# Three-branch RWKV, SGU and convolution block with top-two expert mixture

A Trainium2 kernel in raw Bass, and a series of changes to it. Each change is traced through the code, then its result is given.

The tensor engine projects the input through a four-slot weight ring into two PSUM banks. The compute engines together form an RWKV, a gated-unit and a convolution branch, whose products are merged, mixed, added to the residual and normalised into `x1`. A router then ranks each token's two choices, and 32 expert passes, plus up to 15 more for experts with over 64 tokens, run as loops on the engines. In a pass the Pool queue gathers token rows into `xe`, the tensor engine multiplies by weights that SP loads into two sets, the scalar and vector engines read PSUM, and the scalar queue stores `y_e` to `y_dram`. Explicit semaphores, counted per pass, order all of this, and a final gather into `pair_y` feeds the second residual and normalisation.

## The inputs

The reference program's inputs, by name, type and shape:

~~~text
x: float32 [1, 512, 1024]
w_in_first: float32 [1024, 5792]
w_in_rest: float32 [0, 1024, 5824]
rwkv_mu: float32 [1, 1696]
rwkv_mu_vres: float32 [0, 32]
rwkv_w0: float32 [1, 512]
rwkv_w_up: float32 [1, 32, 512]
rwkv_a0: float32 [1, 512]
rwkv_a_up: float32 [1, 32, 512]
rwkv_g_up: float32 [1, 96, 512]
rwkv_v0: float32 [0, 512]
rwkv_v_up: float32 [0, 32, 512]
rwkv_k_k: float32 [1, 512]
rwkv_k_a: float32 [1, 512]
rwkv_r_k: float32 [1, 8, 64]
rwkv_gn_g: float32 [1, 512]
rwkv_gn_b: float32 [1, 512]
rwkv_w_o: float32 [1, 512, 1024]
sgu_ln_g: float32 [1, 256]
sgu_ln_b: float32 [1, 256]
sgu_w: float32 [1, 4, 128, 128]
sgu_b: float32 [1, 4, 128]
sgu_w_o: float32 [1, 256, 1024]
conv_dw: float32 [1, 31, 256]
conv_db: float32 [1, 256]
conv_ln_g: float32 [1, 256]
conv_ln_b: float32 [1, 256]
conv_w_o: float32 [1, 256, 1024]
w_out: float32 [1, 1024, 1024]
ln1_g: float32 [1, 1024]
ln1_b: float32 [1, 1024]
router_w: float32 [1024, 32]
router_b: float32 [32]
moe_w_gate: float32 [1, 32, 1024, 512]
moe_w_up: float32 [1, 32, 1024, 512]
moe_w_down: float32 [1, 32, 512, 1024]
ln2_g: float32 [1, 1024]
ln2_b: float32 [1, 1024]
~~~

## The kernel

This version passes the check below. Parts that the changes do not touch are left out, as marked.

~~~python
from contextlib import ExitStack
import numpy as np
import concourse.bass as bass
from concourse import mybir
F32 = mybir.dt.float32
I32 = mybir.dt.int32
U32 = mybir.dt.uint32
ALU = mybir.AluOpType
ACT = mybir.ActivationFunctionType
AX_X = mybir.AxisListType.X
ADD, SUB, MUL, MAX = ALU.add, ALU.subtract, ALU.mult, ALU.max
P = 128
T, D = 512, 1024
KT = D // P
TT = T // P
HD = 64
RW = 512
HP = RW // P
LORA_W, LORA_A, LORA_G = 32, 32, 96
SGU = 256
CONV, TAPS = 256, 31
OFF_WL = 3 * RW
OFF_GL = OFF_WL + LORA_W + LORA_A
OFF_SGU = OFF_GL + LORA_G
OFF_CONV = OFF_SGU + 2 * SGU
OFF_GATE = OFF_CONV + 2 * CONV
ALPHA = 2 ** 0.25
LN_EPS, GN_EPS = 1e-5, 64e-5
DECAY_SCALE = float(np.exp(-0.5))
N_EXP, GROUPS, TOPK, FE = 32, 4, 2, 512
PER_GROUP = N_EXP // GROUPS
SLOTS = 64
MORE = T * TOPK // SLOTS - 1
PASSES = N_EXP + MORE + 1
GU = KT * 2 * FE
WD = FE // P * D
CHUNK = 2 * 2 * FE
NCH = (GU + WD) // CHUNK
BIG = 1e30
MU, W0, A0, KK_, KA_, RK_, GNG, GNB, CDB, CLG, CLB, CDW = 0, 14, 18, 22, 26, 30, 34, 38, 42, 44, 46, 48
N_PAR = CDW + 2 * TAPS
CONSTS = {}
# ... lines 43 to 71 left out
TABLE = constant_table()
FILL = {"prep": 16, "turned": 2, "scores0": 4, "scores1": 4, "chain": 1, "y": 3, "mean": 3, "var": 0}
CHUNKS = T // HD
PER_PAIR = (3 * D // P // HP) * KT
FILL["var"] = PER_PAIR - sum(v * (CHUNKS - 1 if k == "chain" else 1) for k, v in FILL.items())
GATE_TILES = 3 * D // P
assert FILL["var"] >= 0
def column_tiles():
    tiles = [(OFF_CONV + P * i, P) for i in range(4)]
    tiles += [(OFF_SGU + SGU + P * i, P) for i in range(2)]
    tiles += [(OFF_SGU + P * i, P) for i in range(2)]
    tiles += [(OFF_WL, LORA_W + LORA_A), (OFF_GL, LORA_G)]
    g = 0
    for hp in range(HP):
        tiles += [(RW * n + P * hp, P) for n in range(3)]
        tiles += [(OFF_GATE + P * (g + i), P) for i in range(GATE_TILES // HP)]
        g += GATE_TILES // HP
    return tiles
TILES = column_tiles()
RING = 4
V_TILES = (4, 5)
def phase_after(tile):
    if tile < 4:
        return tile + 1
    if tile < 6:
        return 8
    return tile + 3
class Gates:
    def __init__(self):
        self.done = 0
    def step(self, n):
        first = self.done
        self.done += n
        return range(first, self.done)
def phase_of_gate(g):
    per = GATE_TILES // HP
    return 12 + (3 + per) * (g // per) + 3 + g % per
def tile_of_phase(ph):
    return ph if ph < 4 else (4 if ph < 8 else ph - 2)
def program(nc, x_tok, xT, w_in, par, table, lora, rows, sgu_b, sgu_wT, w_o, w_out, router_w, zeros, w_gu, w_down, out):
    with ExitStack() as ctx:
        def sb(name, shape, dt=F32):
            return ctx.enter_context(nc.sbuf_tensor(name, shape, dt))
        def sem(name):
            return ctx.enter_context(nc.semaphore(name))
        const = sb("const", [P, TABLE.shape[1]])
        par_sb = sb("par_sb", [P, N_PAR + 8])
        lora_sb = sb("lora_sb", [P, 2, RW])
        xT_sb = sb("xT_sb", [P, KT, T])
# ... lines 121 to 123 left out
        conv_out = sb("conv_out", [P, 2, T])
        rwkv_out = sb("rwkv_out", [P, HP, T])
        raw = sb("raw", [P, 2, T + 1])
        wl_al = sb("wl_al", [P, T])
        gl = sb("gl", [P, T])
        ARENA = 23700
        arena = sb("arena", [P, ARENA])
        proj = ctx.enter_context(nc.psum_tensor("proj", [P, 2, T], F32))
        bank = ctx.enter_context(nc.psum_tensor("bank", [P, 6, T], F32))
        def C(name):
            at, n = CONSTS[name]
            return const[:, at:at + n]
        def par_col(c):
            return par_sb[:, c:c + 1]
        CLG_S, GNG_S, EPS_CONV, EPS_GN = N_PAR, N_PAR + 2, N_PAR + 6, N_PAR + 7
        class Cut:
            def __init__(self, base):
                self.at = base
            def __call__(self, n, **split):
                v = arena[:, self.at:self.at + n]
                self.at += n
                assert self.at <= ARENA, self.at
                return v.rearrange(split["r"], **split["k"]) if split else v
# ... lines 147 to 149 left out
        PADDED = T + TAPS - 1
# ... lines 151 to 171 left out
        VZ = cut(8 * P, r="p (h j n) -> p h j n", k=dict(h=2, j=TT))
        BZ = cut(8 * P, r="p (h j c n) -> p h j c n", k=dict(h=2, j=TT, c=2))
        KZ = cut(8 * P, r="p (h j c n) -> p h j c n", k=dict(h=2, j=TT, c=2))
        rbT = cut(8 * P, r="p (h j n) -> p h j n", k=dict(h=2, j=TT))
        akrkT = cut(16 * P, r="p (h j n) -> p h j n", k=dict(h=2, j=TT))
        G = [[cut(4 * P, r="p (j n) -> p j n", k=dict(j=TT)) for _ in range(6)] for _ in range(2)]
# ... lines 178 to 212 left out
        def late(where, flat, n):
            at = place[where]
            place[where] += n
            return flat[:, at:at + n]
# ... lines 217 to 230 left out
        x1_dram = nc.dram_tensor("x1_rows", (T * 2, D // 2), F32).ap()
        y_dram = nc.dram_tensor("y_rows", (PASSES * SLOTS, D), F32).ap()
        s_const, s_par, s_x, s_small, s_lnrows, s_sgub = map(sem, ["const_in", "par_in", "xT_in", "sgu_par_in", "ln_rows_in", "sgu_bias_in"])
        s_win = [sem(f"ring_in{i}") for i in range(RING)]
        s_proj = sem("proj_done")
        s_projfree = sem("proj_read")
        s_rawfree = sem("raw_read")
        s_dve = sem("dve_seq")
# ... lines 239 to 254 left out
        s_sc, s_scev = sem("scores_psum"), sem("scores_out")
        s_dm, s_da, s_dd = sem("solve_psum"), sem("solve_out_act"), sem("solve_out_dve")
        s_init = sem("state_init")
        s_zero = sem("zeros_set")
        s_cm, s_ce = sem("chain_psum"), sem("chain_out")
        s_ymm, s_y, s_mu, s_yc, s_var, s_out = map(sem, ["y_psum", "y_out", "y_mean", "y_centred", "y_var", "pair_done"])
        s_wo, s_wout, s_xtok = map(sem, ["w_o_in", "w_out_in", "x_tok_in"])
        s_mm3, s_mread, s_m3, s_merged = map(sem, ["branches_psum", "branches_read", "products_ready", "merged_ready"])
        s_mx, s_pre = sem("mixed_psum"), sem("residual_added")
        s_x1, s_st = sem("x1_ready"), sem("stored")
        s_yfree = sem("ye_bank_free")
        s_begun, s_ypad = sem("gathers_begun"), sem("y_rows_zeroed")
        s_x1st, s_rw = sem("x1_stored"), sem("router_par_in")
        s_x1Tp, s_x1T, s_scp, s_score = map(sem, ["x1T_psum", "x1T_out", "scores_in_psum", "scores_ready"])
        s_chosen, s_rank, s_hot, s_tabp, s_tab, s_idxf = map(sem, ["chosen_ready", "rank_psum", "one_hots_ready", "table_psum", "tables_ready", "indices_float"])
        s_w = [[sem(f"w_in{b}_{c}") for c in range(NCH)] for b in range(2)]
        s_used = sem("w_used")
        s_idx, s_xe, s_xe0 = sem("index_ready"), sem("tokens_in"), sem("tokens_zeroed")
        s_xeTp, s_xeT, s_hp, s_silu, s_h, s_hTp, s_hT, s_yp, s_ye, s_yst = map(
            sem, ["xeT_psum", "xeT_out", "h_psum", "silu_ready", "h_ready", "hT_psum", "hT_out", "ye_psum", "ye_ready", "ye_stored"])
        s_pair, s_sum, s_sum2, s_x2 = [sem(f"pair_in{n}") for n in range(8)], sem("pairs_summed"), sem("residual2"), sem("x2_ready")
# ... lines 276 to 278 left out
        def _(sp):
            sp.dma_start(const[:, :], table).then_inc(s_const, 16)
            wv = w_in.rearrange("(k p) c -> p k c", p=P)
            for n, (c0, w) in enumerate(TILES):
                if n >= RING:
                    sp.wait_ge(s_proj, phase_after(n - RING))
                sp.dma_start(ring[:, n % RING, :, 0:w], wv[:, :, c0:c0 + w]).then_inc(s_win[n % RING], 16)
                if n == 0:
                    for k in range(0, KT, 4):
                        sp.dma_start(xT_sb[:, k:k + 4, :], xT[:, k:k + 4, :]).then_inc(s_x, 16)
            for q in range(N_EXP, PASSES):
                sp.dma_start(y_dram[q * SLOTS:(q + 1) * SLOTS, :], zeros).then_inc(s_ypad, 16)
            sp.wait_ge(s_proj, phase_after(len(TILES) - 1))
            sp.dma_start(x1, x_tok.rearrange("(c p) d -> p c d", p=P)).then_inc(s_xtok, 16)
            sp.dma_start(ln_rows, rows[:, 2 * SGU:2 * SGU + 4 * D].partition_broadcast(P).rearrange("p a (i d) -> p (a i) d", i=4)).then_inc(s_lnrows, 16)
            sp.wait_ge(s_dm, 24 * HP)
            sp.dma_start(wo_sb, w_o.rearrange("(k p) n -> p k n", p=P)).then_inc(s_wo, 16)
            sp.wait_ge(s_out, HP)
            sp.dma_start(rw_sb[:, :, :], router_w.rearrange("(k p) e -> p k e", p=P)).then_inc(s_rw, 16)
            sp.dma_start(rb_sb[:, :], rows[:, 2 * SGU + 4 * D:].partition_broadcast(P).rearrange("p a e -> p (a e)")).then_inc(s_rw, 16)
            sp.dma_start(wout_sb, w_out.rearrange("(k p) n -> p k n", p=P)).then_inc(s_wout, 16)
            def chunk_src(e, c):
                n = c * CHUNK
                return w_gu[e, :, n:n + CHUNK] if n < GU else w_down[e, :, n - GU:n - GU + CHUNK]
            def load(b, c, e):
                sp.dma_start(w_set[b][:, c * CHUNK:(c + 1) * CHUNK], chunk_src(e, c)).then_inc(s_w[b][c], 16)
            sp.wait_ge(s_m3, KT)
            for c in range(NCH):
                load(0, c, 0)
            for c in range(TT):
                sp.wait_ge(s_x1, c + 1)
                sp.dma_start(x1_dram.rearrange("(t h) d -> t (h d)", h=2)[c * P:(c + 1) * P, :], x1[:, c, :]).then_inc(s_x1st, 16)
            sp.wait_ge(s_mx, 2 * TT)
            for c in range(NCH):
                load(1, c, 1)
            with sp.Fori(1, N_EXP // 2) as i:
                for b in range(2):
                    for c in range(NCH):
                        sp.wait_ge(s_used, i * (2 * NCH) + (b - 2) * NCH + c + 1)
                        e = sp.snap(i * 2 + b, min_val=0, max_val=N_EXP - 1)
                        n = c * CHUNK
                        src = w_gu[bass.ds(e, 1), :, n:n + CHUNK] if n < GU else w_down[bass.ds(e, 1), :, n - GU:n - GU + CHUNK]
                        sp.dma_start(w_set[b][:, n:n + CHUNK], src.rearrange("a p n -> (a p) n")).then_inc(s_w[b][c], 16)
            sp.wait_ge(s_tab, 3)
            more = sp.value_load(more_i[0:1, 0:1], min_val=0, max_val=MORE)
            with sp.If(more > 0):
                with sp.Fori(0, more) as i:
                    e = sp.value_load(more_exp[0:1, bass.ds(i, 1)], min_val=0, max_val=N_EXP - 1)
                    for c in range(NCH):
                        sp.wait_ge(s_used, i * NCH + (N_EXP - 1) * NCH + c + 1)
                        n = c * CHUNK
                        src = w_gu[bass.ds(e, 1), :, n:n + CHUNK] if n < GU else w_down[bass.ds(e, 1), :, n - GU:n - GU + CHUNK]
                        sp.dma_start(w_set[0][:, n:n + CHUNK], src.rearrange("a p n -> (a p) n")).then_inc(s_w[0][c], 16)
            for c in range(TT):
                sp.wait_ge(s_x2, c + 1)
                sp.dma_start(out[c * P:(c + 1) * P, :], x1[:, c, :]).then_inc(s_st, 16)
            sp.wait_ge(s_st, 16 * TT)
        @block.gpsimd
        def _(pool):
            pool.dma_start(sgu_w, sgu_wT).then_inc(s_small, 16)
            pool.dma_start(sgu_ln, rows[:, 0:2 * SGU].partition_broadcast(P).rearrange("p a (i d) -> p (a i) d", i=2)).then_inc(s_small, 16)
            for g in range(4):
                pool.dma_start(sgu_bias[HD * (g % 2):HD * (g % 2) + HD, g // 2, :],
                               sgu_b[g:g + 1, :].partition_broadcast(HD).rearrange("p a q -> p (a q)")).then_inc(s_sgub, 16)
            pool.memset(conv_in[:, :, 0:TAPS - 1], 0.0).then_inc(s_pads, 1)
            pool.memset(raw[:, :, 0:1], 0.0).then_inc(s_pads, 1)
# ... lines 345 to 349 left out
            for z in (VZ, BZ, KZ):
                pool.memset(z, 0.0).then_inc(s_zero, 1)
            for hp in range(HP):
                pool.wait_ge(s_ch, hp + 1)
                if hp:
# ... lines 355 to 359 left out
                pool.wait_ge(s_init, 2 * hp + 1)
                pool.tensor_copy(state[HD:P, :, :, :].rearrange("p c h n -> p (c h) n"),
                                 C("ident_twice")[HD:P, :].unsqueeze(1).broadcast_to([HD, 2 * CHUNKS, HD])).then_inc(s_init, 1)
            pool.wait_ge(s_init, 2 * HP)
            for m in range(KT):
                pool.wait_ge(s_m3, m + 1)
                pool.tensor_tensor(mtmp[:, 0, :], mtmp[:, 0, :], mtmp[:, 1, :], ADD).then_inc(s_pool, 1)
                pool.wait_ge(s_pool, m + 1)
                pool.tensor_tensor(merged[:, m, :], mtmp[:, 0, :], mtmp[:, 2, :], ADD).then_inc(s_merged, 1)
            pool.wait_ge(s_ypad, 16 * (PASSES - N_EXP))
            pool.wait_ge(s_mm3, KT)
            pool.wait_ge(s_merged, KT)
            pool.memset(xe, 0.0).then_inc(s_xe0, 1)
            pool.wait_ge(s_tab, 3)
            pool.wait_ge(s_xe0, 1)
            pool.wait_ge(s_x1st, 16 * TT)
            last_half_row, last_row = pool.to_reg(2 * T - 1), pool.to_reg(PASSES * SLOTS - 1)
            def gather(p):
                pool.tensor_copy(idx_now[:, 0:1], idx_tab[:, bass.ds(p, 1)]).then_inc(s_idx, 1)
                pool.wait_ge(s_idx, p + 1)
                pool.sem_inc(s_begun, 1)
                pool.indirect_dma_start(xe, None, x1_dram, bass.IndirectOffsetOnAxis(ap=idx_now[:, 0:1], axis=0),
                                        bounds_check=last_half_row, oob_is_err=False).then_inc(s_xe, 16)
            gather(0)
            with pool.Fori(0, N_EXP) as i:
                pool.wait_ge(s_xe, i * 16 + 16)
                pool.wait_ge(s_xeTp, i + 1)
                gather(i + 1)
            more = pool.value_load(more_i[0:1, 0:1], min_val=0, max_val=MORE)
            with pool.If(more > 0):
                with pool.Fori(0, more) as i:
                    pool.wait_ge(s_xe, i * 16 + 16 * (N_EXP + 1))
                    pool.wait_ge(s_xeTp, i + N_EXP + 1)
                    gather(i + N_EXP + 1)
            pool.wait_ge(s_xe, more * 16 + 16 * (N_EXP + 1))
            pool.wait_ge(s_yst, more * 32 + 32 * N_EXP)
            pool.sem_inc(s_begun, 1)
            for c in range(TT):
                for k in range(TOPK):
                    n = TOPK * c + k
                    pool.indirect_dma_start(pair_y[:, n, :], None, y_dram,
                                            bass.IndirectOffsetOnAxis(ap=pos_i[:, k * TT + c:k * TT + c + 1], axis=0),
                                            bounds_check=last_row, oob_is_err=False).then_inc(s_pair[n], 16)
        @block.scalar
        def _(act):
            act.dma_start(par_sb[:, 0:N_PAR], par).then_inc(s_par, 16)
            act.dma_start(lora_sb[:, :, :], lora).then_inc(s_par, 16)
            state_ = {"phase": 0, "raw": 0, "seq": 0}
            def take(out, func, rows_=P, **kw):
                ph = state_["phase"]
                act.wait_ge(s_proj, ph + 1)
                n = SGU if 4 <= ph < 8 else T
                act.activation(out, proj[0:rows_, ph % 2, 0:n], func, **kw).then_inc(s_projfree, 1)
                state_["phase"] += 1
            def take_raw(rows_=P):
                n = state_["raw"]
                if n == 0:
                    act.wait_ge(s_pads, 2)
                if n >= 2:
                    act.wait_ge(s_rawfree, n - 1)
                ph = state_["phase"]
                act.wait_ge(s_proj, ph + 1)
                act.activation(raw[0:rows_, n % 2, 1:T + 1], proj[0:rows_, ph % 2, :], ACT.Copy).then_inc(s_projfree, 1)
                state_["phase"] += 1
                state_["raw"] += 1
            for i in range(2):
# ... lines 426 to 449 left out
            def evac_gates(n):
                for mm in gate.step(n):
                    if mm % KT == KT - 1:
                        g = mm // KT
                        assert state_["phase"] == phase_of_gate(g)
                        take(gates[:, g, :], ACT.Sigmoid)
            for hp in range(HP):
# ... lines 457 to 481 left out
                def out(stage, dst, b, inc=True):
                    for g in range(2):
                        act.wait_ge(s_dm, 24 * hp + 2 * (stage - 1) + g + 1)
                        src = bank[:, 3 * g + b, :].rearrange("p (j n) -> p j n", j=TT)
                        for d, part in dst:
                            ins = act.activation(d(g), src[:, :, 0:part], ACT.Copy)
                        ins.then_inc(s_da, 1)
                out(1, [(lambda g: G[g][2], P)], 0)
                out(2, [(lambda g: G[g][0], P)], 0)
                for g in range(2):
                    act.wait_ge(s_dm, 24 * hp + 2 * 2 + g + 1)
                    act.activation(G[g][2], bank[:, 3 * g, :].rearrange("p (j n) -> p j n", j=TT), ACT.Copy)
                    act.activation(X0[:, g, :, HD:P], bank[:, 3 * g + 1, 0:TT * HD].rearrange("p (j n) -> p j n", j=TT),
                                   ACT.Copy).then_inc(s_da, 1)
                out(5, [(lambda g: G[g][1], P)], 0)
                for st in (6, 8, 10):
                    out(st, [(lambda g: G[g][2], P)], 1)
                out(12, [(lambda g: out2[:, g, :, :], P)], 1)
                evac_gates(FILL["chain"] * (CHUNKS - 1))
# ... lines 501 to 507 left out
            for c in range(TT):
                act.wait_ge(s_lnvar, c + 1)
                act.activation(ln_rs[:, c:c + 1], ln_rs[:, c:c + 1], ACT.Sqrt).then_inc(s_lnroot, 1)
                act.wait_ge(s_x1Tp, c + 1)
                b = 2 * (c % 2)
                act.activation(x1T[:, c % 2, :, :], bank[:, b:b + 2, :].rearrange("p b (k t) -> p (b k) t", k=4), ACT.Copy).then_inc(s_x1T, 1)
            act.wait_ge(s_scp, 1)
            act.activation(scores[:, :, :], bank[:, 4, 0:TT * N_EXP].rearrange("p (c e) -> p c e", c=TT), ACT.Sigmoid).then_inc(s_score, 1)
            act.wait_ge(s_tab, 3)
            act.sem_inc(s_yfree, 1)
            def one_pass(p):
                act.wait_ge(s_hp, p + 1)
                act.activation(h_silu, bank[:, 0, 0:FE // 2], ACT.Silu).then_inc(s_silu, 1)
                act.wait_ge(s_yp, p + 1)
                act.activation(y_e, bank[:, 1, :], ACT.Copy, scale=gate_tab[:, bass.ds(p, 1)]).then_inc(s_ye, 1)
                act.wait_ge(s_ye, p + 1)
                act.sem_inc(s_yfree, 1)
                dst = y_dram.rearrange("(q s) (h d) -> q h s d", s=SLOTS, h=2)
                for h in range(2):
                    act.dma_start(dst[bass.ds(p, 1), h, :, :].rearrange("q s d -> (q s) d"), y_e[SLOTS * h:SLOTS * h + SLOTS, :]).then_inc(s_yst, 16)
                act.wait_ge(s_yst, p * 32 + 32)
            with act.Fori(0, N_EXP) as i:
                one_pass(i)
            more = act.value_load(more_i[0:1, 0:1], min_val=0, max_val=MORE)
            with act.If(more > 0):
                with act.Fori(0, more) as i:
                    one_pass(i + N_EXP)
            for c in range(TT):
                act.wait_ge(s_lnvar2, c + 1)
                act.activation(ln_rs[:, c:c + 1], ln_rs[:, c:c + 1], ACT.Sqrt).then_inc(s_lnroot2, 1)
        @block.vector
        def _(dve):
            seq = {"n": 0, "raw": 0}
            def then(ins):
                seq["n"] += 1
                ins.then_inc(s_dve, 1)
                dve.wait_ge(s_dve, seq["n"])
# ... lines 545 to 549 left out
            dve.wait_ge(s_scaled, 1)
            dve.wait_ge(s_projfree, 4)
            dve.wait_ge(s_pads, 2)
            for i in range(2):
# ... lines 554 to 565 left out
            def shift(dst, mu, rows_=P, done=None):
                n = seq["raw"]
                seq["raw"] += 1
                ph = 10 + n if n < 2 else 12 + (3 + GATE_TILES // HP) * ((n - 2) // 3) + (n - 2) % 3
                dve.wait_ge(s_projfree, ph + 1)
                now, before = raw[0:rows_, n % 2, 1:T + 1], raw[0:rows_, n % 2, 0:T]
                then(dve.tensor_tensor(dst, before, now, SUB))
                dve.scalar_tensor_tensor(dst, dst, par_sb[0:rows_, MU + mu:MU + mu + 1], now, MUL, ADD).then_inc(s_rawfree, 1)
            dve.wait_ge(s_projfree, 8)
            for c in range(TT):
                ins = dve.bn_stats(sgu_stat[:, c, :], sgu_v[:, c, :])
# ... lines 577 to 604 left out
            dve.wait_ge(s_sgub, 64)
            dve.wait_ge(s_projfree, 10)
            for i in range(2):
                ins = dve.tensor_tensor(sgu_mix[:, i, :].rearrange("p (c q) -> p c q", c=TT),
# ... lines 609 to 616 left out
            for hp in range(HP):
# ... lines 618 to 665 left out
                    def mask(name, n=P):
                        at = CONSTS[name][0]
                        return const[:, at:at + n].unsqueeze(1).broadcast_to([P, TT, n])
# ... lines 669 to 677 left out
                def stage(n, f):
                    for g in range(2):
                        dve.wait_ge(s_dm, 24 * hp + 2 * (n - 1) + g + 1)
                        f(g, lambda b: bank[:, 3 * g + b, :].rearrange("p (j n) -> p j n", j=TT)).then_inc(s_dd, 1)
                def grow(g, b):
                    return dve.tensor_tensor(G[g][5], G[g][5], b(2), ADD)
                def grow_and_keep(g, b):
                    grow(g, b)
                    return dve.tensor_copy(G[g][1], b(1))
# ... lines 687 to 711 left out
            for m in range(KT):
                dve.wait_ge(s_mm3, m + 1)
                if m == 0:
                    dve.wait_ge(s_projfree, phase_of_gate(GATE_TILES - 1) + 1)
                if m:
                    dve.wait_ge(s_merged, m)
# ... lines 718 to 721 left out
            for c in range(TT):
# ... lines 723 to 738 left out
                then(dve.tensor_tensor(x1[:, c, :], x1[:, c, :], ln_rows[:, 0, :], MUL))
                dve.tensor_tensor(x1[:, c, :], x1[:, c, :], ln_rows[:, 1, :], ADD).then_inc(s_x1, 1)
            def bc(name, shape, n=None):
                v = C(name) if n is None else C(name)[:, 0:n]
                return v.unsqueeze(1).broadcast_to([P, shape, n or CONSTS[name][1]])
            NG = TT * GROUPS
# ... lines 745 to 772 left out
            KC = TOPK * TT
            hot_f = hot[:, :, :, :].rearrange("p k c e -> p (k c) e")
            work = rt[0].rearrange("p (n e) -> p n e", n=KC)
            GATE_, RANK, QUOT, EXP_, BASE, PASS_, POS, TMP, FLAG = range(2, 11)
            def picked(dst, row):
                then(dve.tensor_tensor(work, hot_f, row, MUL))
                then(dve.tensor_reduce(small[:, dst, :], work, AX_X, ADD))
# ... lines 780 to 795 left out
            EXTRA, INCL, FIRST, ZERO = range(4)
# ... lines 797 to 799 left out
            for n in range(2, T // SLOTS):
                dve.scalar_tensor_tensor(count[:, EXTRA, :], bank[:, 5, TT * N_EXP:(TT + 1) * N_EXP], float(SLOTS * n), count[:, EXTRA, :], ALU.is_gt, ADD).then_inc(s_dve, 1)
                dve.scalar_tensor_tensor(small[:, QUOT, :], small[:, RANK, :], float(SLOTS * n), small[:, QUOT, :], ALU.is_ge, ADD).then_inc(s_dve, 1)
                seq["n"] += 2
                dve.wait_ge(s_dve, seq["n"])
# ... lines 805 to 808 left out
            for q in range(0, 16, 4):
                then(dve.tensor_tensor(grid, count[:, INCL, :].unsqueeze(1).broadcast_to([P, 4, N_EXP]),
                                       C("iota")[:, q:q + 4].unsqueeze(2).broadcast_to([P, 4, N_EXP]), ALU.is_le))
                then(dve.tensor_reduce(more_f[:, q:q + 4], grid, AX_X, ADD))
            dve.tensor_scalar(more_exp[:, :], more_f[:, :], float(N_EXP - 1), None, ALU.min).then_inc(s_tab, 1)
            dve.tensor_copy(more_i[:, :], count[:, INCL, N_EXP - 1:N_EXP]).then_inc(s_tab, 1)
            picked(EXP_, bc("iota", KC, N_EXP))
            picked(BASE, count[:, FIRST, :].unsqueeze(1).broadcast_to([P, KC, N_EXP]))
# ... lines 817 to 834 left out
            then(dve.scalar_tensor_tensor(idx_f[:, :], tab[:, 1, :], 2.0, idx_f[:, :], MUL, ADD))
            dve.tensor_scalar(idx_tab[:, :], idx_f[:, :], C("half"), None, ADD).then_inc(s_tab, 1)
            def one_pass(p, tokens_only=False):
                dve.wait_ge(s_hp, p + 1)
                dve.wait_ge(s_silu, p + 1)
                dve.tensor_tensor(h_e, h_silu, bank[:, 0, FE // 2:FE], MUL).then_inc(s_h, 1)
                turned(p + 1)
                dve.wait_ge(s_hTp, p + 1)
                dve.tensor_copy(hT, bank[:, 3, 0:FE // 2].rearrange("p (c s) -> p c s", c=2)).then_inc(s_hT, 1)
            def turned(p):
                dve.wait_ge(s_xeTp, p + 1)
                dve.tensor_copy(xeT, bank[:, 2, :].rearrange("p (c s) -> p c s", c=4)).then_inc(s_xeT, 1)
# ... lines 847 to 853 left out
            for c in range(TT):
# ... lines 855 to 867 left out
                then(dve.tensor_tensor(x1[:, c, :], x1[:, c, :], ln_rows[:, 2, :], MUL))
                dve.tensor_tensor(x1[:, c, :], x1[:, c, :], ln_rows[:, 3, :], ADD).then_inc(s_x2, 1)
        @block.tensor
        def _(pe):
            st = {"phase": 0, "tile": 0}
            def open_phase():
                ph = st["phase"]
                st["phase"] += 1
                if ph >= 2:
                    pe.wait_ge(s_projfree, ph - 1)
                return ph % 2
            def tile_in():
                n = st["tile"]
                st["tile"] += 1
                pe.wait_ge(s_win[n % RING], 16 * (n // RING + 1))
                return n % RING
            def channels(w=P):
                slot, b = tile_in(), open_phase()
                for k in range(KT):
                    ins = pe.matmul(proj[0:w, b, :], ring[:, slot, k, 0:w], xT_sb[:, k, :], start=(k == 0), stop=(k == KT - 1))
                ins.then_inc(s_proj, 1)
# ... lines 889 to 924 left out
            def fill(n):
                for mm in gate.step(n):
                    k = mm % KT
                    if k == 0:
                        gate_at["slot"], gate_at["bank"] = tile_in(), open_phase()
                    ins = pe.matmul(proj[:, gate_at["bank"], :], ring[:, gate_at["slot"], k, :], xT_sb[:, k, :],
                                    start=(k == 0), stop=(k == KT - 1))
                    if k == KT - 1:
                        ins.then_inc(s_proj, 1)
            for hp in range(HP):
# ... lines 935 to 972 left out
                def stage(acts, dves, products):
                    for g in range(2):
                        if acts:
                            pe.wait_ge(s_da, 16 * hp + 2 * (acts - 1) + g + 1)
                        if dves:
                            pe.wait_ge(s_dd, 16 * hp + 2 * (dves - 1) + g + 1)
                        for b, terms, n in products(*G[g], g):
                            for j in range(TT):
                                for i, (lhsT, rhs) in enumerate(terms):
                                    ins = pe.matmul(bank[:, 3 * g + b, j * n:j * n + n], lhsT(j), rhs(j),
                                                    start=(i == 0), stop=(i == len(terms) - 1))
                        ins.then_inc(s_dm, 1)
                def of(t):
                    return lambda j: t[:, j, :]
# ... lines 987 to 1031 left out
                fill(FILL["var"])
            pe.wait_ge(s_out, HP)
            pe.wait_ge(s_wo, 16)
            for m in range(KT):
                if m >= 2:
                    pe.wait_ge(s_m3, m - 1)
                parts = [(0, rwkv_out, 0, 4), (1, sgu_out, 4, 2), (2, conv_out, 6, 2)]
                for n, src, k0, nk in parts:
                    for k in range(nk):
                        ins = pe.matmul(bank[:, 3 * (m % 2) + n, :], wo_sb[:, k0 + k, m * P:(m + 1) * P], src[:, k, :],
                                        start=(k == 0), stop=(k == nk - 1))
                ins.then_inc(s_mm3, 1)
            def mix(c):
                for i in range(2):
                    n = 2 * c + i
                    if n >= 2:
                        pe.wait_ge(s_pre, n - 1)
                    for k in range(KT):
                        if n == 0:
                            pe.wait_ge(s_merged, k + 1)
                        ins = pe.matmul(proj[:, n % 2, :], merged[:, k, c * P:(c + 1) * P], wout_sb[:, k, T * i:T * i + T],
                                        start=(k == 0), stop=(k == KT - 1))
                    ins.then_inc(s_mx, 1)
            def turn_x1(c):
                pe.wait_ge(s_x1, c + 1)
                if c >= 2:
                    pe.wait_ge(s_x1T, c - 1)
                for k in range(KT):
                    ins = pe.transpose(bank[:, 2 * (c % 2) + k // 4, P * (k % 4):P * (k % 4) + P], x1[:, c, k * P:(k + 1) * P], C("ident"))
                ins.then_inc(s_x1Tp, 1)
            def router(c):
                pe.wait_ge(s_x1T, c + 1)
                for k in range(KT):
                    ins = pe.matmul(bank[:, 4, c * N_EXP:(c + 1) * N_EXP], x1T[:, c % 2, k, :], rw_sb[:, k, :],
                                    start=(k == 0), stop=(k == KT - 1))
                if c == TT - 1:
                    ins.then_inc(s_scp, 1)
            pe.wait_ge(s_wout, 16)
            pe.wait_ge(s_projfree, st["phase"])
            mix(0)
            pe.wait_ge(s_m3, KT)
            pe.wait_ge(s_rw, 32)
            for c in range(TT):
                if c + 1 < TT:
                    mix(c + 1)
                turn_x1(c)
                if c:
                    router(c - 1)
            router(TT - 1)
            pe.wait_ge(s_chosen, 1)
            for c in range(TT):
                for n in range(c + 1):
                    pe.matmul(bank[:, 5, c * N_EXP:(c + 1) * N_EXP], C("earlier") if n == c else C("ones"), chosen[:, n, :],
                              start=(n == 0), stop=(n == c))
            for n in range(TT):
                ins = pe.matmul(bank[:, 5, TT * N_EXP:(TT + 1) * N_EXP], C("ones"), chosen[:, n, :], start=(n == 0), stop=(n == TT - 1))
            ins.then_inc(s_rank, 1)
            for n in range(TOPK * TT):
                pe.wait_ge(s_hot, n + 1)
                if n == 0:
                    pe.wait_ge(s_score, 1)
                ins = pe.matmul(bank[:, 4, 0:3 * PASSES], slot_hot[:, n, :], pass_hot[:, n, :, :], start=(n == 0), stop=(n == TOPK * TT - 1))
            ins.then_inc(s_tabp, 1)
            pe.wait_ge(s_tab, 3)
            def turn(p):
                pe.wait_ge(s_xe, p * 16 + 16)
                pe.wait_ge(s_xeT, p)
                for c in range(4):
                    ins = pe.transpose(bank[:, 2, c * P:(c + 1) * P], xe[:, c * P:(c + 1) * P], C("ident"))
                ins.then_inc(s_xeTp, 1)
            def one_pass(p, b, loads):
                pe.wait_ge(s_xeT, p + 1)
                gu = w_set[b][:, 0:GU].rearrange("p (k h i n) -> p k h i n", k=KT, h=2, i=2)
                for k in range(KT):
                    if k % 2 == 0:
                        pe.wait_ge(s_w[b][k // 2], loads)
                    for h in range(2):
                        ins = pe.matmul(bank[SLOTS * h:SLOTS * h + SLOTS, 0, :], xeT[:, k % 4, SLOTS * (k // 4):SLOTS * (k // 4) + SLOTS],
                                        gu[:, k, h, :, :], start=(k == 0), stop=(k == KT - 1))
                    if k == KT - 1:
                        ins.then_inc(s_hp, 1)
                    elif k % 2 == 1:
                        ins.then_inc(s_used, 1)
                turn(p + 1)
                pe.wait_ge(s_h, p + 1)
                for c in range(2):
                    ins = pe.transpose(bank[:, 3, c * P:(c + 1) * P], h_e[:, c * P:(c + 1) * P], C("ident"))
                ins.then_inc(s_hTp, 1)
                pe.sem_inc(s_used, 1)
                pe.wait_ge(s_hT, p + 1)
                pe.wait_ge(s_yfree, p + 1)
                wd = w_set[b][:, GU:].rearrange("p (f h n) -> p f h n", f=4, h=2)
                for f in range(4):
                    if f % 2 == 0:
                        pe.wait_ge(s_w[b][4 + f // 2], loads)
                    for h in range(2):
                        ins = pe.matmul(bank[SLOTS * h:SLOTS * h + SLOTS, 1, :], hT[:, f % 2, SLOTS * (f // 2):SLOTS * (f // 2) + SLOTS],
                                        wd[:, f, h, :], start=(f == 0), stop=(f == 3))
                    if f == 1:
                        ins.then_inc(s_used, 1)
                ins.then_inc(s_yp, 1)
                pe.wait_ge(s_yp, p + 1)
                pe.sem_inc(s_used, 1)
            turn(0)
            with pe.Fori(0, N_EXP // 2) as i:
# ... lines 1137 to 1142 left out
def tiles_of(v):
    return v.reshape(-1, P).T
def kernel(**inputs):
    import concourse.bacc as bacc
    from concourse.bass_utils import run_bass_kernel_spmd
    a = {k: np.asarray(v) for k, v in inputs.items()}
    mu = a["rwkv_mu"][0]
    cols = [tiles_of(mu[0:3 * RW])]
    for at, n in ((OFF_WL, LORA_W + LORA_A), (OFF_GL, LORA_G)):
        col = np.zeros((P, 1), np.float32)
        col[:n, 0] = mu[at:at + n]
        cols.append(col)
# ... lines 1155 to 1157 left out
    cols += [dw[:, P * i:P * i + P].T for i in range(2)]
    lora = np.zeros((P, 2, RW), np.float32)
    lora[0:LORA_W, 0] = a["rwkv_w_up"][0]
    lora[LORA_W:LORA_W + LORA_A, 0] = a["rwkv_a_up"][0]
    lora[0:LORA_G, 1] = a["rwkv_g_up"][0]
    arrays = {
        "x_tok": a["x"][0],
        "xT": a["x"][0].T.reshape(KT, P, T).transpose(1, 0, 2),
        "w_in": a["w_in_first"],
        "par": np.concatenate(cols, 1),
        "table": TABLE,
        "lora": lora,
        "rows": np.concatenate([a[n].reshape(-1) for n in ("sgu_ln_g", "sgu_ln_b", "ln1_g", "ln1_b", "ln2_g", "ln2_b", "router_b")])[None],
        "sgu_b": a["sgu_b"][0],
        "sgu_wT": a["sgu_w"][0].transpose(2, 0, 1),
        "w_o": np.concatenate([a["rwkv_w_o"][0], a["sgu_w_o"][0], a["conv_w_o"][0]], 0),
        "w_out": a["w_out"][0],
        "router_w": a["router_w"],
        "zeros": np.zeros((SLOTS, D), np.float32),
        "w_gu": np.stack([a[n][0].reshape(N_EXP, KT, P, 2, FE // 2) for n in ("moe_w_gate", "moe_w_up")], 4)
                  .transpose(0, 2, 1, 3, 4, 5).reshape(N_EXP, P, GU),
        "w_down": a["moe_w_down"][0].reshape(N_EXP, FE // P, P, D).transpose(0, 2, 1, 3).reshape(N_EXP, P, WD),
    }
    nc = bacc.Bacc("TRN2", target_bir_lowering=False, num_devices=1)
    aps = []
    for name, v in arrays.items():
        arrays[name] = v = np.ascontiguousarray(v)
        aps.append(nc.dram_tensor(name, v.shape, mybir.dt.from_np(v.dtype), kind="ExternalInput").ap())
    out = nc.dram_tensor("out", (T, D), F32, kind="ExternalOutput").ap()
    program(nc, *aps, out)
    r = run_bass_kernel_spmd(nc, [arrays], core_ids=[0])
    return r.results[0]["out"].reshape(1, T, D)
~~~

## The check

Each version is built for the chip and then run in the instruction-level simulator with its race detector on. The run must end, and the outputs must be finite and agree with the reference within bounds. A version can fail by a data race (a PSUM bank conflict among them), a semaphore race, a deadlock, NaN or inf, wrong values, a read of memory that it has not written, or a refusal by the build. The simulator fills memory that was never written with NaN and refuses most reads of bytes that still belong to an earlier tile.

## Change 1, to the kernel above

~~~diff
--- before.py
+++ after.py
@@ -519,9 +519,9 @@
                 act.wait_ge(s_hp, p + 1)
                 act.activation(h_silu, bank[:, 0, 0:FE // 2], ACT.Silu).then_inc(s_silu, 1)
                 act.wait_ge(s_yp, p + 1)
+                act.wait_ge(s_yst, p * 32)
                 act.activation(y_e, bank[:, 1, :], ACT.Copy, scale=gate_tab[:, bass.ds(p, 1)]).then_inc(s_ye, 1)
                 act.wait_ge(s_ye, p + 1)
-                act.sem_inc(s_yfree, 1)
                 dst = y_dram.rearrange("(q s) (h d) -> q h s d", s=SLOTS, h=2)
                 for h in range(2):
                     act.dma_start(dst[bass.ds(p, 1), h, :, :].rearrange("q s d -> (q s) d"), y_e[SLOTS * h:SLOTS * h + SLOTS, :]).then_inc(s_yst, 16)
~~~

The change adds a wait for `s_yst` at `p * 32` before the scalar engine writes `y_e`, and removes the `s_yfree` increment that followed that write in each pass. Two things are to be checked: whether `s_yfree` reaches the `p + 1` that the tensor engine's `one_pass` waits for in every pass, and whether `y_e` is rewritten only after the previous pass's stores have completed.

The tensor engine's pass p executes `pe.wait_ge(s_yfree, p + 1)` before its products into bank 1. `act.sem_inc(s_yfree, 1)` ahead of `act.Fori(0, N_EXP)` runs once and makes the count 1. The increment inside the scalar `one_pass`, one per pass, is the deleted line. Pass 0 needs 1 and proceeds; pass 1 needs 2 and finds 1.

For `y_e`, scalar pass p now waits for `s_yst` at `p * 32` before the write, and `act.wait_ge(s_yst, p * 32 + 32)` still ends each pass. Two stores of 16 make 32 per pass, so the previous stores have completed before a rewrite, and this place holds.

The halt comes in pass 1. The tensor engine stops before the products that post `s_yp` a second time. The scalar engine, in its own pass 1, waits for `s_yp` at 2, and past that wait its pass adds nothing to `s_yfree`. Vector, Pool and SP then wait on `s_hp`, `s_xeTp` and `s_used`, which only further tensor-engine work raises.

Verdict: it deadlocks.

Result: the version deadlocked.

~~~text
DeadlockException: Deadlock detected!
simulate(): machine quiescent with 5 timeline(s) still parked — deadlock:
  The program has branches, so an instruction said to be still to come may never run.
  Core 0: PE is stuck at I-4329 (EventSemaphore, just before kernel.py:1128): ye_bank_free (Sem177) is 1 and must be >= 2. Everything found on this core that adds to it has run; ACT I-916 (EventSemaphore, just after kernel.py:515) is the last in program order.
  Core 0: SP is stuck at I-4445 (FusedRegOps, just before kernel.py:321): w_used (Sem204) is 10 and must be >= 11. PE I-4246 (Matmult, kernel.py:1109) adds 1 on each pass of its loop, and PE is stuck in that loop at I-4329; 17 more instructions would add to it.
[cut]
~~~

## Change 2, to the kernel above

~~~diff
--- before.py
+++ after.py
@@ -262,7 +262,6 @@
         s_mm3, s_mread, s_m3, s_merged = map(sem, ["branches_psum", "branches_read", "products_ready", "merged_ready"])
         s_mx, s_pre = sem("mixed_psum"), sem("residual_added")
         s_x1, s_st = sem("x1_ready"), sem("stored")
-        s_yfree = sem("ye_bank_free")
         s_begun, s_ypad = sem("gathers_begun"), sem("y_rows_zeroed")
         s_x1st, s_rw = sem("x1_stored"), sem("router_par_in")
         s_x1Tp, s_x1T, s_scp, s_score = map(sem, ["x1T_psum", "x1T_out", "scores_in_psum", "scores_ready"])
@@ -286,16 +285,13 @@
                 if n == 0:
                     for k in range(0, KT, 4):
                         sp.dma_start(xT_sb[:, k:k + 4, :], xT[:, k:k + 4, :]).then_inc(s_x, 16)
-            for q in range(N_EXP, PASSES):
-                sp.dma_start(y_dram[q * SLOTS:(q + 1) * SLOTS, :], zeros).then_inc(s_ypad, 16)
             sp.wait_ge(s_proj, phase_after(len(TILES) - 1))
             sp.dma_start(x1, x_tok.rearrange("(c p) d -> p c d", p=P)).then_inc(s_xtok, 16)
             sp.dma_start(ln_rows, rows[:, 2 * SGU:2 * SGU + 4 * D].partition_broadcast(P).rearrange("p a (i d) -> p (a i) d", i=4)).then_inc(s_lnrows, 16)
-            sp.wait_ge(s_dm, 24 * HP)
-            sp.dma_start(wo_sb, w_o.rearrange("(k p) n -> p k n", p=P)).then_inc(s_wo, 16)
             sp.wait_ge(s_out, HP)
             sp.dma_start(rw_sb[:, :, :], router_w.rearrange("(k p) e -> p k e", p=P)).then_inc(s_rw, 16)
             sp.dma_start(rb_sb[:, :], rows[:, 2 * SGU + 4 * D:].partition_broadcast(P).rearrange("p a e -> p (a e)")).then_inc(s_rw, 16)
+            sp.dma_start(wo_sb, w_o.rearrange("(k p) n -> p k n", p=P)).then_inc(s_wo, 16)
             sp.dma_start(wout_sb, w_out.rearrange("(k p) n -> p k n", p=P)).then_inc(s_wout, 16)
             def chunk_src(e, c):
                 n = c * CHUNK
@@ -366,7 +362,6 @@
                 pool.tensor_tensor(mtmp[:, 0, :], mtmp[:, 0, :], mtmp[:, 1, :], ADD).then_inc(s_pool, 1)
                 pool.wait_ge(s_pool, m + 1)
                 pool.tensor_tensor(merged[:, m, :], mtmp[:, 0, :], mtmp[:, 2, :], ADD).then_inc(s_merged, 1)
-            pool.wait_ge(s_ypad, 16 * (PASSES - N_EXP))
             pool.wait_ge(s_mm3, KT)
             pool.wait_ge(s_merged, KT)
             pool.memset(xe, 0.0).then_inc(s_xe0, 1)
@@ -514,18 +509,16 @@
             act.wait_ge(s_scp, 1)
             act.activation(scores[:, :, :], bank[:, 4, 0:TT * N_EXP].rearrange("p (c e) -> p c e", c=TT), ACT.Sigmoid).then_inc(s_score, 1)
             act.wait_ge(s_tab, 3)
-            act.sem_inc(s_yfree, 1)
             def one_pass(p):
                 act.wait_ge(s_hp, p + 1)
                 act.activation(h_silu, bank[:, 0, 0:FE // 2], ACT.Silu).then_inc(s_silu, 1)
                 act.wait_ge(s_yp, p + 1)
+                act.wait_ge(s_yst, p * 32)
                 act.activation(y_e, bank[:, 1, :], ACT.Copy, scale=gate_tab[:, bass.ds(p, 1)]).then_inc(s_ye, 1)
                 act.wait_ge(s_ye, p + 1)
-                act.sem_inc(s_yfree, 1)
                 dst = y_dram.rearrange("(q s) (h d) -> q h s d", s=SLOTS, h=2)
                 for h in range(2):
                     act.dma_start(dst[bass.ds(p, 1), h, :, :].rearrange("q s d -> (q s) d"), y_e[SLOTS * h:SLOTS * h + SLOTS, :]).then_inc(s_yst, 16)
-                act.wait_ge(s_yst, p * 32 + 32)
             with act.Fori(0, N_EXP) as i:
                 one_pass(i)
             more = act.value_load(more_i[0:1, 0:1], min_val=0, max_val=MORE)
@@ -1101,6 +1094,7 @@
                 ins.then_inc(s_xeTp, 1)
             def one_pass(p, b, loads):
                 pe.wait_ge(s_xeT, p + 1)
+                pe.wait_ge(s_h, p)
                 gu = w_set[b][:, 0:GU].rearrange("p (k h i n) -> p k h i n", k=KT, h=2, i=2)
                 for k in range(KT):
                     if k % 2 == 0:
@@ -1119,7 +1113,7 @@
                 ins.then_inc(s_hTp, 1)
                 pe.sem_inc(s_used, 1)
                 pe.wait_ge(s_hT, p + 1)
-                pe.wait_ge(s_yfree, p + 1)
+                pe.wait_ge(s_ye, p)
                 wd = w_set[b][:, GU:].rearrange("p (f h n) -> p f h n", f=4, h=2)
                 for f in range(4):
                     if f % 2 == 0:
~~~

The change drops the zero-fill of `y_dram`, loads `wo_sb` after the `s_out` wait, moves the `s_yst` wait ahead of the `y_e` write, and replaces `s_yfree` with waits on `s_ye` and `s_h`. Two things are to be checked: whether every `y_dram` row gathered into `pair_y` is stored by some pass, and whether `s_ye` at `p` protects bank 1 until its previous contents are read.

Pass p stores `dst[bass.ds(p, 1), h, :, :]` for both h, so all 64 rows of that pass are written in full. The scalar engine runs passes 0 to 31 and then `more` others, taken from the last `INCL` count. For n from 2 to 7, `EXTRA` grows where an expert's count exceeds 64n, and `QUOT` where a choice's rank reaches 64n. A rank is below its expert's count, so a choice's quotient stays within that expert's extra passes. Gathered rows belong to passes that run, and Pool first waits for `s_yst` at 32 for each of them.

The activation that reads bank 1 in pass p - 1 raises `s_ye` to p, and `pe.wait_ge(s_ye, p)` precedes pass p's writes there. For p = 0 the earlier `x1` transposes were copied out under `s_x1T`, which `router` awaited. `s_h` at p likewise covers bank 0. `wo_sb` now loads once `s_out` counts every pair as done, a wait that the tensor engine itself makes before `s_wo`, so the later load cannot block it. `y_e` is rewritten at `s_yst` of 32p, the whole count issued so far; the Trainium skill's "DMA: Bandwidth & Descriptors" says a full count means landed data.

Verdict: it passes the check.

Result: the version passed the check.

## Change 3, on top of change 2

This one passes the check and is taken as given; later changes start from it.

~~~diff
--- before.py
+++ after.py
@@ -108,7 +108,7 @@
     return 12 + (3 + per) * (g // per) + 3 + g % per
 def tile_of_phase(ph):
     return ph if ph < 4 else (4 if ph < 8 else ph - 2)
-def program(nc, x_tok, xT, w_in, par, table, lora, rows, sgu_b, sgu_wT, w_o, w_out, router_w, zeros, w_gu, w_down, out):
+def program(nc, x_tok, xT, w_in, par, table, lora, rows, sgu_b, sgu_wT, w_o, w_out, router_w, w_gu, w_down, out):
     with ExitStack() as ctx:
         def sb(name, shape, dt=F32):
             return ctx.enter_context(nc.sbuf_tensor(name, shape, dt))
@@ -262,7 +262,7 @@
         s_mm3, s_mread, s_m3, s_merged = map(sem, ["branches_psum", "branches_read", "products_ready", "merged_ready"])
         s_mx, s_pre = sem("mixed_psum"), sem("residual_added")
         s_x1, s_st = sem("x1_ready"), sem("stored")
-        s_begun, s_ypad = sem("gathers_begun"), sem("y_rows_zeroed")
+        s_begun = sem("gathers_begun")
         s_x1st, s_rw = sem("x1_stored"), sem("router_par_in")
         s_x1Tp, s_x1T, s_scp, s_score = map(sem, ["x1T_psum", "x1T_out", "scores_in_psum", "scores_ready"])
         s_chosen, s_rank, s_hot, s_tabp, s_tab, s_idxf = map(sem, ["chosen_ready", "rank_psum", "one_hots_ready", "table_psum", "tables_ready", "indices_float"])
@@ -372,7 +372,7 @@
             def gather(p):
                 pool.tensor_copy(idx_now[:, 0:1], idx_tab[:, bass.ds(p, 1)]).then_inc(s_idx, 1)
                 pool.wait_ge(s_idx, p + 1)
-                pool.sem_inc(s_begun, 1)
+                pool.wait_ge(s_x1st, 16 * TT)
                 pool.indirect_dma_start(xe, None, x1_dram, bass.IndirectOffsetOnAxis(ap=idx_now[:, 0:1], axis=0),
                                         bounds_check=last_half_row, oob_is_err=False).then_inc(s_xe, 16)
             gather(0)
@@ -388,7 +388,7 @@
                     gather(i + N_EXP + 1)
             pool.wait_ge(s_xe, more * 16 + 16 * (N_EXP + 1))
             pool.wait_ge(s_yst, more * 32 + 32 * N_EXP)
-            pool.sem_inc(s_begun, 1)
+            pool.wait_ge(s_tab, 3)
             for c in range(TT):
                 for k in range(TOPK):
                     n = TOPK * c + k
@@ -1167,7 +1167,6 @@
         "w_o": np.concatenate([a["rwkv_w_o"][0], a["sgu_w_o"][0], a["conv_w_o"][0]], 0),
         "w_out": a["w_out"][0],
         "router_w": a["router_w"],
-        "zeros": np.zeros((SLOTS, D), np.float32),
         "w_gu": np.stack([a[n][0].reshape(N_EXP, KT, P, 2, FE // 2) for n in ("moe_w_gate", "moe_w_up")], 4)
                   .transpose(0, 2, 1, 3, 4, 5).reshape(N_EXP, P, GU),
         "w_down": a["moe_w_down"][0].reshape(N_EXP, FE // P, P, D).transpose(0, 2, 1, 3).reshape(N_EXP, P, WD),
~~~

## Change 4, on top of change 3

~~~diff
--- before.py
+++ after.py
@@ -372,7 +372,7 @@
             def gather(p):
                 pool.tensor_copy(idx_now[:, 0:1], idx_tab[:, bass.ds(p, 1)]).then_inc(s_idx, 1)
                 pool.wait_ge(s_idx, p + 1)
-                pool.wait_ge(s_x1st, 16 * TT)
+                pool.sem_inc(s_begun, 1)
                 pool.indirect_dma_start(xe, None, x1_dram, bass.IndirectOffsetOnAxis(ap=idx_now[:, 0:1], axis=0),
                                         bounds_check=last_half_row, oob_is_err=False).then_inc(s_xe, 16)
             gather(0)
@@ -388,7 +388,7 @@
                     gather(i + N_EXP + 1)
             pool.wait_ge(s_xe, more * 16 + 16 * (N_EXP + 1))
             pool.wait_ge(s_yst, more * 32 + 32 * N_EXP)
-            pool.wait_ge(s_tab, 3)
+            pool.sem_inc(s_begun, 1)
             for c in range(TT):
                 for k in range(TOPK):
                     n = TOPK * c + k
@@ -1034,7 +1034,9 @@
                         ins = pe.matmul(bank[:, 3 * (m % 2) + n, :], wo_sb[:, k0 + k, m * P:(m + 1) * P], src[:, k, :],
                                         start=(k == 0), stop=(k == nk - 1))
                 ins.then_inc(s_mm3, 1)
-            def mix(c):
+            pe.wait_ge(s_wout, 16)
+            pe.wait_ge(s_projfree, st["phase"])
+            for c in range(TT):
                 for i in range(2):
                     n = 2 * c + i
                     if n >= 2:
@@ -1045,13 +1047,6 @@
                         ins = pe.matmul(proj[:, n % 2, :], merged[:, k, c * P:(c + 1) * P], wout_sb[:, k, T * i:T * i + T],
                                         start=(k == 0), stop=(k == KT - 1))
                     ins.then_inc(s_mx, 1)
-            def turn_x1(c):
-                pe.wait_ge(s_x1, c + 1)
-                if c >= 2:
-                    pe.wait_ge(s_x1T, c - 1)
-                for k in range(KT):
-                    ins = pe.transpose(bank[:, 2 * (c % 2) + k // 4, P * (k % 4):P * (k % 4) + P], x1[:, c, k * P:(k + 1) * P], C("ident"))
-                ins.then_inc(s_x1Tp, 1)
             def router(c):
                 pe.wait_ge(s_x1T, c + 1)
                 for k in range(KT):
@@ -1059,15 +1054,15 @@
                                     start=(k == 0), stop=(k == KT - 1))
                 if c == TT - 1:
                     ins.then_inc(s_scp, 1)
-            pe.wait_ge(s_wout, 16)
-            pe.wait_ge(s_projfree, st["phase"])
-            mix(0)
             pe.wait_ge(s_m3, KT)
             pe.wait_ge(s_rw, 32)
             for c in range(TT):
-                if c + 1 < TT:
-                    mix(c + 1)
-                turn_x1(c)
+                pe.wait_ge(s_x1, c + 1)
+                if c >= 2:
+                    pe.wait_ge(s_x1T, c - 1)
+                for k in range(KT):
+                    ins = pe.transpose(bank[:, 2 * (c % 2) + k // 4, P * (k % 4):P * (k % 4) + P], x1[:, c, k * P:(k + 1) * P], C("ident"))
+                ins.then_inc(s_x1Tp, 1)
                 if c:
                     router(c - 1)
             router(TT - 1)
~~~

The change restores the two `s_begun` increments and makes the tensor engine issue all the `mix` products before the first transpose of `x1`, where the two were interleaved. Two things are to be checked: whether the transposes write `bank` only after its earlier contents are read, and whether every `s_pre` count the mixing loop waits for can be reached before any `s_x1Tp` increment.

The transposes write banks 0 to 3, which held branch products. `pe.wait_ge(s_m3, KT)` precedes them, and from c = 2 `pe.wait_ge(s_x1T, c - 1)` waits for the scalar copy of the tile two back. Their destination is safe.

The mixing loop issues two products per c and, from n = 2, waits for `s_pre` at n - 1. The vector engine adds the residual for two halves per c, so its iterations 0 and 1 bring `s_pre` to 4. Product n = 6 wants 5, which needs vector iteration 2. That queue is strict FIFO, as the Trainium skill's "PSUM — Partial Sum Buffer" states, so iteration 1 must first finish its normalisation and post `s_x1`.

Iteration 1 needs the root in `ln_rs[:, 1:2]`. The scalar loop makes that root in its second trip, after `act.wait_ge(s_x1Tp, c + 1)` of its first, which wants 1. The first `s_x1Tp` increment is now behind the whole mixing loop, with the count at 0. Tensor waits for vector, vector for scalar, and scalar for tensor.

Verdict: it deadlocks.

Result: the version deadlocked.

~~~text
DeadlockException: Deadlock detected!
simulate(): machine quiescent with 61 timeline(s) still parked — deadlock:
  core 0 I-161: parked on SemWait { wait: SyncWait { sync_type: semaphore, id: 175, ant_name: Some("x1_ready"), wait_mode: sem_ge_imm, wait_value: Some(2), wait_reg: None }, receive_overhead_ns: 0 }
  core 0 I-1839: parked on SemWait { wait: SyncWait { sync_type: semaphore, id: 136, ant_name: Some("ln_deviation"), wait_mode: sem_ge_imm, wait_value: Some(2), wait_reg: None }, receive_overhead_ns: 7 }
  core 0 I-1841: parked on DeviceAcquire { device: Engine { engine: DVE, component: WAIT_STAGE }, role: OTHER, parts: DeviceParts { mask: 65535, mode: 0 } }
  core 0 I-1843: parked on DeviceAcquire { device: Engine { engine: DVE, component: WAIT_STAGE }, role: OTHER, parts: DeviceParts { mask: 65535, mode: 0 } }
[cut]
~~~
